# A change to a kernel

A Trainium2 kernel in raw Bass. Each change is traced through the code before it is run; then its result is given, and at the end why.

## The inputs

From the reference program:

~~~python
D_MODEL = 1024
BATCH = 1
SEQ = 512
DEPTH = 1
HEAD_DIM = 64
BLK = 128
A_GROUPS = ((128, 1), (512, 4), (2048, 16))
A_HEADS = 4
B_Q_HEADS = 8
B_KV_HEADS = 2
B_WINDOW = 128
C_HEADS = 4
N_BRANCH = 3
NUM_BUCKETS = 32
MAX_DISTANCE = max(w for w, _ in A_GROUPS)
D_FF = 4 * D_MODEL
CONV_WIDTH = 3
EPS = 1e-6
A_WIDTH = A_HEADS * HEAD_DIM
B_WIDTH = B_Q_HEADS * HEAD_DIM
C_WIDTH = C_HEADS * HEAD_DIM
B_GROUP = B_Q_HEADS // B_KV_HEADS
N_A_GROUP_HEADS = len(A_GROUPS) * A_HEADS
N_BIAS_HEADS = N_A_GROUP_HEADS + B_Q_HEADS
A_QKV_COLS = 3 * N_A_GROUP_HEADS * HEAD_DIM
B_Q_COLS = B_WIDTH
B_KV_COLS = 2 * B_KV_HEADS * HEAD_DIM
C_QKV_COLS = 3 * C_WIDTH
GATE_COLS = N_BRANCH * D_MODEL
OFF_B_Q = A_QKV_COLS
OFF_B_KV = OFF_B_Q + B_Q_COLS
OFF_C = OFF_B_KV + B_KV_COLS
OFF_GATE = OFF_C + C_QKV_COLS
IN_COLS = OFF_GATE + GATE_COLS
SCALE = HEAD_DIM ** -0.5
DEPTH_2 = 2
N_META = 16
CHUNK = 128
D_MIX = D_MODEL
RET_HEADS = 4
RET_DK = 128
RET_DV = 128
RET_THETA = 10000.0
def setup_inputs(seed=0):
    out = dict(first_inputs(seed))
    for name, value in second_inputs(seed + 1).items():
        if name != "x":
            out[name + "_2"] = value
    return out
def setup_inputs(seed=0):
    import zlib
    import numpy as np
    out = dict(_drawn_inputs(seed))
    spreads = {}
    factors = {'sinks': 4.407, 'diff_lambda_k1_2': 6.89, 'diff_lambda_k2_2': 8.0}
    for name, (base, spread) in spreads.items():
        noise = np.random.default_rng([zlib.crc32(name.encode()), seed]).standard_normal(out[name].shape)
        drawn = base * np.exp(spread * noise) if base else spread * noise
        out[name] = __import__('jax').numpy.asarray(drawn.astype(out[name].dtype))
    for name, factor in factors.items():
        out[name] = (out[name] * factor).astype(out[name].dtype)
    return out
~~~

## The kernel

This version passes the check below. Parts that the changes do not touch are left out, as marked.

~~~python
import math
from contextlib import ExitStack
import numpy as np
import concourse.bass as bass
from concourse import mybir
F32 = mybir.dt.float32
F32R = mybir.dt.float32r
ACT = mybir.ActivationFunctionType
ALU = mybir.AluOpType
AX = mybir.AxisListType
P = 128
DM = 1024
KT = DM // P
SEQ = 512
META = 16
T1, T2 = SEQ, SEQ + META
NBLK = SEQ // P
EPS = 1e-6
NEG = -1e30
HD = 64
SCALE = HD ** -0.5
# ... lines 22 to 29 left out
LAYERS = 2
FF2_TILES = 2816 // P
RQ, RK, DQ, DK, RV, DV, RG = 0, 4, 8, 12, 16, 20, 24
N_MIX = 28
# ... lines 34 to 73 left out
def program(nc, x_d, meta_d, stream_d, params_d, const1_d, const2_d, bias_lhs_d, bias_rhs_d, scratch, out_d):
    ctx = ExitStack()
    with ctx:
        def alloc(stack, name, shape, dt=F32):
            return stack.enter_context(nc.sbuf_tensor(name, shape, dt))
        def sem(name):
            return ctx.enter_context(nc.semaphore(name))
        xT = alloc(ctx, "xT", [P, KT, T2])
        h_hi = alloc(ctx, "h_hi", [P, KT, T2], F32R)
        h_lo = alloc(ctx, "h_lo", [P, KT, T2], F32R)
# ... lines 84 to 86 left out
        tmp = alloc(ctx, "tmp", [P, 4, T2])
# ... lines 88 to 91 left out
        stat = alloc(ctx, "stat", [P, 48])
# ... lines 93 to 99 left out
        neg_lam = alloc(ctx, "neg_lam", [P, LAYERS])
# ... lines 101 to 113 left out
        ident, ones, eps = par("ident"), par("ones"), par("eps")
# ... lines 115 to 145 left out
        def con2(name):
            a, n = CONST2[name]
            return const2[:, a:a + n]
# ... lines 149 to 154 left out
        with ExitStack() as s:
            f2_hi = alloc(s, "f2_hi", [P, FF2_TILES, T2], F32R)
            f2_lo = alloc(s, "f2_lo", [P, FF2_TILES, T2], F32R)
        with ExitStack() as s:
            yr_lo = alloc(s, "yr_lo", [P, RET_HEADS, T2], F32R)
            alloc(s, "mix_rk_dq", [P, DK - RK, T2])
            yd_lo = alloc(s, "yd_lo", [P, DIFF_HEADS, T2], F32R)
# ... lines 162 to 172 stand in the diff
            am = alloc(s, "am", [META, DIFF_HEADS, META])
# ... lines 174 to 180 stand in the diff
        ro_meta = alloc(ctx, "ro_meta", [META, 2, P])
        ro = tmp[:, 2:4, 0:SEQ]
        ps = ctx.enter_context(nc.psum_tensor("ps", [P, 8, 512], F32))
# ... lines 184 to 186 left out
        slot_free = [sem("slot_free0"), sem("slot_free1")]
# ... lines 188 to 194 left out
        x_new, h_hi_done, h_lo_done = sem("x_new"), sem("h_hi_done"), sem("h_lo_done")
# ... lines 196 to 212 left out
        half_a, px_free, swap_done, rope_done = sem("half_a"), sem("px_free"), sem("swap_done"), sem("rope_done")
        tanh_done, gate_done = sem("tanh_done"), sem("gate_done")
        dv_t, dv_read = sem("dv_t"), sem("dv_read")
        f_s, f_max, f_exp, f_a, f_t = sem("f_s"), sem("f_max"), sem("f_exp"), sem("f_a"), sem("f_t")
        f_read, f_o, od_read, m0_done = sem("f_read"), sem("f_o"), sem("od_read"), sem("m0_done")
        fm_s, fm_max, fm_exp, fm_a, fm_t = sem("fm_s"), sem("fm_max"), sem("fm_exp"), sem("fm_a"), sem("fm_t")
# ... lines 219 to 222 left out
        rt_done, rv_read, kd_done = sem("rt_done"), sem("rv_read"), sem("kd_done")
        sc_done, sd_done, st_done, state_done = sem("sc_done"), sem("sd_done"), sem("st_done"), sem("state_done")
        ro_done, bn_done, r_rstd_done, rn_done = sem("ro_done"), sem("bn_done"), sem("r_rstd_done"), sem("rn_done")
        rb_done, ry_done, rh_done, rl_done = sem("rb_done"), sem("ry_done"), sem("rh_done"), sem("rl_done")
# ... lines 227 to 235 left out
        def halves(ap, n):
            return ap.rearrange("p (a n) -> p a n", a=1 if n == T1 else 2)
        def bank(b, n):
            return ps[:, b:b + 1, 0:T1] if n == T1 else ps[:, b:b + 2, 0:T2 // 2]
# ... lines 240 to 315 left out
        HALF = T2 // 2
# ... lines 317 to 321 left out
        ND = len(diff_units)
        SLOT_P, SLOT_T = 4, 5
# ... lines 324 to 328 left out
        N_TB = 5
# ... lines 330 to 336 stand in the diff
                    FF1_TILES + FF2_TILES * (2 * L + which))
        def mix_base(L):
            return (U_B2 + UNITS_FF2) // 2 + UNITS_LAYER // 2 * L, (G_B2 + GROUPS_FF2) // 2 + GROUPS_LAYER // 2 * L
        block = ctx.enter_context(nc.Block())
        @block.sync
        def _(sp):
# ... lines 343 to 350 left out
            first = N_JOBS1 // 2
            for L in range(LAYERS):
# ... lines 353 to 358 left out
                first = u0 + N_MIX // 2
# ... lines 360 to 412 left out
        def _(act):
# ... lines 414 to 567 left out
            for part in range(2):
                u0 = U_FF1 + UNITS_FF1_HALF * part
                with act.Fori(0, FF1_HALF) as j:
                    jj = FF1_HALF * part + j
                    for s in range(2):
                        split_hi(*following(u0 // 2 + j, s))
                        act.wait_ge(slot_free[s], (G_FF1 + GROUPS_FF1_HALF * part) // 2 + j + 1)
                        nc.scalar.activation(cv[:, s, :], u_pad[:, s, 2:], ACT.Identity,
                                             scale=conv[:, at(jj + FF1_TILES * s), 2],
                                             bias=conv[:, at(jj + FF1_TILES * s), 3]).then_inc(tap_done, 1)
# ... lines 578 to 590 left out
            def ffn2(which, L):
                u0, g0, a0 = ffn2_base(which, L)
# ... lines 593 to 608 left out
            def mixer(L):
                u0, g0 = mix_base(L)
                def swap(p, part):
                    t = order[p]
                    ring = ringed.index(p)
                    cols, step = slice(HALF * part, HALF * (part + 1)), 32 if t >= DQ else 64
                    if p and not part:
                        act.wait_ge(half_a, (N_MIX - 1) * L + p)
# ... lines 617 to 629 left out
                def gate_tanh(p):
                    act.wait_ge(px_free, 2 * N_MIX * L + 2 * p + 2)
                    ring = ringed.index(p)
                    before = ringed[ring - 2]
                    act.wait_ge(rope_done, 32 * L + 2 * roped.index(before) + 2)
                    nc.scalar.activation(tmp[:, ring % 2, :], mix[:, order[p], :], ACT.Tanh, scale=0.5).then_inc(tanh_done, 1)
# ... lines 636 to 642 stand in the diff
                    act.wait_ge(f_max, ND * L + n + 1)
                    for m in range(2):
                        shift = stat[:, 8 + 4 * s + m:9 + 4 * s + m]
# ... lines 646 to 657 stand in the diff
                    h, b = diff_units[n]
# ... lines 659 to 665 stand in the diff
                    s = n % 2
# ... lines 667 to 674 stand in the diff
                    dst, src = yd_hi[:, h, 0:SEQ], ps[:, 5 if h == 3 else 2, :]
# ... lines 676 to 682 stand in the diff
                                         ACT.Copy).then_inc(fm_read, 1)
                def m_out():
                    act.wait_ge(fm_o, L + 1)
                    nc.scalar.activation(odm[:, :, :].rearrange("p a n -> p (a n)"), ps[0:META, 2, :], ACT.Copy)
                    for h in range(DIFF_HEADS):
                        last = nc.scalar.activation(sd[0:META, 0, h * P:(h + 1) * P], ps[0:META, 2, h * P:(h + 1) * P], ACT.Square,
                                                    scale=P ** -0.5, accum_out=m_small[:, 2, 4 + h:5 + h])
                    last.then_inc(odm_read, 1)
                def m_upper():
                    act.wait_ge(tb_done, N_TB * L + TB_AT["m"] + 1)
                    nc.scalar.activation(yd_hi[:, :, SEQ:T2], ps[:, 2, 0:DIFF_HEADS * META].rearrange("p (a n) -> p a n", n=META),
                                         ACT.Identity, scale=subw[:, L:L + 1]).then_inc(dh_done, 1)
# ... lines 695 to 701 stand in the diff
                def retention(p, point):
                    for h, stage in slot_r.get((p, point), []):
                        if stage == 1:
                            r_values(h)
                        if stage == 6:
                            r_upper(h)
                for p in range(N_MIX):
                    half, s = u0 + p // 2, p % 2
                    t, n_p, n_t = order[p], p - SLOT_P, p - SLOT_T
# ... lines 711 to 734 left out
                    if p == SLOT_TB3:
                        d_upper(3)
# ... lines 737 to 742 stand in the diff
                    for s in range(2):
                        split_hi(*following(u0 + i, s))
                        act.wait_ge(slot_free[s], g0 + i - N_MIX // 2 + 1)
                        h_upper(q, 2 * i + s - N_MIX, q + 2, T2)
                with act.Fori(N_MIX // 2, (N_MIX + KT) // 2) as i:
# ... lines 748 to 754 left out
        def _(dve):
# ... lines 756 to 977 left out
            for part in range(2):
                u0 = U_FF1 + UNITS_FF1_HALF * part
                g0 = G_FF1 + GROUPS_FF1_HALF * part
# ... lines 981 to 1001 left out
                with dve.Fori(0, KT // 2) as i:
                    for s in range(2):
# ... lines 1004 to 1008 left out
                        if part == 0:
                            V.tensor_copy(y, ps[:, 2 * s, :]).then_inc(slot_free[s], 1)
                        else:
                            V.tensor_tensor(y, y, ps[:, 2 * s, :], ALU.add).then_inc(slot_free[s], 1)
# ... lines 1013 to 1020 left out
            dve.wait_ge(const2_in, 16)
            stat_inverse(4, T2)
            def ffn2(which, L):
                u0, g0, a0 = ffn2_base(which, L)
                with dve.Fori(0, FF2_TILES) as j:
                    r = halves(rstd[:, :], T2)
                    dve.drain()
                    dve.wait_ge(unit_done, 2 * (u0 + j) + 1)
                    V.tensor_tensor(halves(tmp[:, 0, :], T2), bank(0, T2), r, ALU.mult).then_inc(slot_free[0], 1)
                    split_lo(*following(u0 + j, 0))
                    dve.wait_ge(unit_done, 2 * (u0 + j) + 2)
                    V.tensor_tensor(halves(tmp[:, 1, :], T2), bank(2, T2), r, ALU.mult).then_inc(slot_free[1], 1)
                    dve.drain()
                    dve.wait_ge(silu_done, a0 - FF1_TILES + j + 1)
                    V.tensor_tensor(tmp[:, 1, :], tmp[:, 1, :], tmp[:, 0, :], ALU.mult).then_inc(a_tmp, 1)
                    split_lo(*following(u0 + j, 1))
                    dve.wait_ge(ah_done, a0 + j + 1)
                    V.tensor_tensor(tile(f2_lo, j, T2), tmp[:, 1, :], tile(f2_hi, j, T2).bitcast(F32), ALU.subtract
                                    ).then_inc(al_done, 1)
                V.memset(sumsq[:, :], 0.0)
                q = 3 + 3 * L + 2 * which
                with dve.Fori(0, KT // 2) as i:
                    for s in range(2):
                        for n in range(3):
                            c = 3 * s + n
                            split_lo(*following(u0 + FF2_TILES + 3 * i + c // 2, c % 2))
                        dve.wait_ge(unit_done, 2 * (u0 + FF2_TILES) + 6 * i + 3 * s + 3)
                        x = tile(xT, 2 * i + s, T2)
                        V.scalar_tensor_tensor(halves(x, T2), bank(2 * s, T2), 0.5, halves(x, T2), ALU.mult, ALU.add
                                               ).then_inc(slot_free[s], 1)
                        new_x(q, 2 * i + s, x)
                dve.drain()
                dve.sem_inc(sumsq_done, 1)
                stat_inverse(q + 2, T2)
            def mixer(L):
                u0, g0 = mix_base(L)
                dmask = con2("dmask")
                decay = con2("decay").rearrange("p (h n) -> p h n", n=P)
                q_decay = con2("q_decay").rearrange("p (h n) -> p h n", n=P)
# ... lines 1060 to 1063 left out
                def evict(p, part):
                    t, cols = order[p], slice(HALF * part, HALF * (part + 1))
                    x, src = mix[:, t, cols], ps[:, px_banks(p)[part], 0:HALF]
                    if p in roped:
                        c, ring = 2 if t >= DQ else 0, ringed.index(p)
                        dve.wait_ge(swap_done, 32 * L + 2 * roped.index(p) + part + 1)
                        V.tensor_tensor(x, src, rope[:, c, cols], ALU.mult).then_inc(px_free, 1)
# ... lines 1071 to 1073 left out
                        V.tensor_tensor(x, x, swapped, ALU.add).then_inc(rope_done, 1)
                    else:
                        if p and not part:
                            dve.wait_ge(half_a, (N_MIX - 1) * L + p)
                        else:
                            dve.wait_ge(unit_done, 2 * u0 + p + 1)
                        V.tensor_tensor(x, src, rstd[:, cols], ALU.mult).then_inc(px_free, 1)
                def gate(p):
                    g = mix[:, order[p], :]
                    dve.wait_ge(tanh_done, 4 * L + order[p] - RG + 1)
                    V.scalar_tensor_tensor(g, tmp[:, ringed.index(p) % 2, :], 1.0, g, ALU.add, ALU.mult).then_inc(gate_done, 1)
                def d_max(n):
                    h, b = diff_units[n]
                    s, nk = n % 2, P * (b + 1)
                    dve.wait_ge(f_s, ND * L + n + 1)
                    end = META + nk if b < NBLK - 1 else nk
                    diag = ps[:, 3 * s:3 * s + 2, end - P:end]
# ... lines 1091 to 1122 stand in the diff
                    V.tensor_tensor(x, x, d_rstd[:, h % 2, :].unsqueeze(2).broadcast_to([P, NBLK, P]), ALU.mult
                                    ).then_inc(od_scaled, 1)
# ... lines 1125 to 1137 left out
                def m_norm():
                    dve.wait_ge(fm_exp, L + 1)
                    rec = m_small[:, 1, :]
# ... lines 1141 to 1148 left out
                    V.tensor_tensor(am[:, :, :], em[:, 0::2, :], em[:, 1::2, :], ALU.add).then_inc(fm_a, 1)
# ... lines 1150 to 1162 left out
                    return ap.unsqueeze(1).broadcast_to([P, NBLK, P])
                def r_keys(h):
# ... lines 1165 to 1171 stand in the diff
                    dve.wait_ge(sc_done, 4 * L + h + 1)
                    V.tensor_tensor(by_chunk(sd[:, s, :]), by_chunk(ps[:, b0, :]), each_chunk(decay[:, h, :]), ALU.mult)
                    V.tensor_tensor(sd_meta[:, s, :], ps[0:META, b0 + 2, 0:META], decay[0:META, h, 0:META], ALU.mult)
# ... lines 1175 to 1187 left out
                def r_stats(h):
                    s, b0 = h % 2, 3 * (h % 2)
                    dve.wait_ge(ro_done, 4 * L + h + 1)
# ... lines 1191 to 1205 left out
                def r_gated(h):
                    b0, w = 3 * (h % 2), gn_half[:, 4 * L + h:4 * L + h + 1]
                    dve.wait_ge(rb_done, 4 * L + h + 1)
                    dve.drain()
                    V.scalar_tensor_tensor(mix[:, RK + h, 0:SEQ], ps[:, b0 + 1, :], w, mix[:, RG + h, 0:SEQ], ALU.mult, ALU.mult)
                    V.scalar_tensor_tensor(mix[:, RK + h, SEQ:T2], ps[:, b0, 0:META], w, mix[:, RG + h, SEQ:T2], ALU.mult, ALU.mult
                                           ).then_inc(ry_done, 1)
                def r_lower(h):
                    dve.wait_ge(rh_done, 4 * L + h + 1)
                    V.tensor_tensor(yr_lo[:, h, :], mix[:, RK + h, :], yr_hi[:, h, :].bitcast(F32), ALU.subtract
                                    ).then_inc(rl_done, 1)
# ... lines 1217 to 1232 left out
                for p in range(N_MIX):
                    half, s = u0 + p // 2, p % 2
                    t, n_p, n_t = order[p], p - SLOT_P, p - SLOT_T
# ... lines 1236 to 1242 left out
                    if 0 <= n_p < ND:
                        d_max(n_p)
# ... lines 1245 to 1254 stand in the diff
                    if p - 1 in slot_tb or p - 1 == SLOT_TB3 - 1:
                        pass
# ... lines 1257 to 1264 left out
                    if 0 <= n_t < ND and n_t % 4 == 3:
# ... lines 1266 to 1274 stand in the diff
                q = 4 + 3 * L
                def out_pair(i):
                    for s in range(2):
# ... lines 1278 to 1284 stand in the diff
                dve.drain()
# ... lines 1286 to 1296 left out
        def _(pe):
            T = nc.tensor
            def unit(half, s, out, x_hi, x_lo, ks, n, start=True, stop=True, step=None):
                pe.wait_ge(lo_done, 2 * half + s + 1)
                for j, k in enumerate(ks):
                    if step is not None:
                        step(k)
                    for r, (w, x) in enumerate(((w_hi, x_hi), (w_hi, x_lo), (w_lo, x_hi))):
                        for p, c0, c1 in parts(n):
                            last = T.matmul(out[:, p, :], w[:, s, j * P:(j + 1) * P], x[:, k, c0:c1],
                                            start=start and j == 0 and r == 0,
                                            stop=stop and j == len(ks) - 1 and r == 2)
                last.then_inc(unit_done, 1)
# ... lines 1310 to 1316 left out
            def burst(q, r, n):
# ... lines 1318 to 1323 left out
                def step(k):
# ... lines 1325 to 1328 left out
            def streamed(q, r, n):
                def step(k):
                    if k == KT - 1:
                        sum_features(r, n)
                    pe.wait_ge(h_lo_done, KT * q + k + 1)
                return step
            step, rest = burst(0, 0, T1)
# ... lines 1336 to 1501 left out
            with pe.Fori(1, KT // 2) as i:
                for s in range(2):
                    pe.wait_ge(slot_free[s], G_OUT1 // 2 + i)
                    unit(U_OUT1 // 2 + i, s, bank(2 * s, T1), m_hi, m_lo, range(KT), T1)
            sum_features(1, T1)
            for part in range(2):
                half0 = (U_FF1 + UNITS_FF1_HALF * part) // 2
                slot0 = (G_FF1 + GROUPS_FF1_HALF * part) // 2
                def up_pair(j):
                    for s in range(2):
                        pe.wait_ge(slot_free[s], slot0 + j)
                        unit(half0 + j, s, bank(2 * s, T1), h_hi, h_lo, range(KT), T1)
                if part == 0:
                    step, rest = burst(1, 2, T1)
                    pe.wait_ge(slot_free[0], slot0)
                    unit(half0, 0, bank(0, T1), h_hi, h_lo, range(KT), T1, step=step)
                    rest()
                    pe.wait_ge(slot_free[1], slot0)
# ... lines 1520 to 1522 left out
                with pe.Fori(0, KT // 2) as i:
                    for s in range(2):
                        pe.wait_ge(slot_free[s], slot0 + FF1_HALF + i)
                        for n in range(2):
                            pe.wait_ge(al_done, FF1_HALF * part + KT * (n + 1))
                            unit(half0 + FF1_HALF + 2 * i + s, n, bank(2 * s, T1), f1_hi, f1_lo,
                                 range(KT * n, KT * (n + 1)), T1, start=n == 0, stop=n == 1)
            sum_features(3, T1)
            def first_pair(u0, g0, step, rest=None):
                pe.wait_ge(slot_free[0], g0)
                unit(u0, 0, bank(0, T2), h_hi, h_lo, range(KT), T2, step=step)
                if rest is not None:
                    rest()
                pe.wait_ge(slot_free[1], g0)
                unit(u0, 1, bank(2, T2), h_hi, h_lo, range(KT), T2)
            def ffn2(which, L):
                u0, g0, a0 = ffn2_base(which, L)
                def up_pair(j):
                    for s in range(2):
                        pe.wait_ge(slot_free[s], g0 + j)
                        unit(u0 + j, s, bank(2 * s, T2), h_hi, h_lo, range(KT), T2)
                if which == 1:
                    first_pair(u0, g0, streamed(4 + 3 * L, 6 + 3 * L, T2))
                with pe.Fori(1, FF2_TILES) as j:
                    up_pair(j)
                with pe.Fori(0, KT // 2) as i:
                    for s in range(2):
                        pe.wait_ge(slot_free[s], g0 + FF2_TILES + i)
                        for n in range(3):
                            c, ks = 3 * s + n, range(KT * n, min(KT * (n + 1), FF2_TILES))
                            pe.wait_ge(al_done, a0 + ks[-1] + 1)
                            unit(u0 + FF2_TILES + 3 * i + c // 2, c % 2, bank(2 * s, T2), f2_hi, f2_lo, ks, T2,
                                 start=n == 0, stop=n == 2)
            def mixer(L):
                u0, g0 = mix_base(L)
                def tile_ready(t):
                    p = where[t]
                    if p in roped:
                        pe.wait_ge(rope_done, 32 * L + 2 * roped.index(p) + 2)
                    else:
                        pe.wait_ge(px_free, 2 * N_MIX * L + 2 * p + 2)
                def unit_half(p, part):
                    s, half = p % 2, u0 + p // 2
                    if p >= 3:
                        pe.wait_ge(px_free, 2 * N_MIX * L + 2 * px_before(p) + part - 1)
# ... lines 1568 to 1574 left out
                def dv_transpose(h):
                    tile_ready(DV + h)
                    if h == 0:
                        pe.wait_ge(px_free, 2 * N_MIX * L + 6)
                    else:
                        pe.wait_ge(dv_read, 4 * L + h)
# ... lines 1581 to 1587 left out
                def d_products(n):
# ... lines 1589 to 1594 left out
                    else:
                        pe.wait_ge(px_free, 2 * N_MIX * L + 4 + 2 * n)
                    if b == NBLK - 1:
                        pe.wait_ge(dv_read, 4 * L + h + 1)
# ... lines 1599 to 1614 left out
                def d_transpose(n):
                    h, b = diff_units[n]
                    s = n % 2
# ... lines 1618 to 1625 stand in the diff
                    if b == 0:
                        pe.wait_ge(dv_read, 4 * L + h + 1)
                    pe.wait_ge(f_read, ND * L + n + 1)
# ... lines 1629 to 1631 left out
                    T.matmul(ps[:, 3 * s, 0:P], aT_meta[:, s, :], v_meta[:, 4 + h, :], start=False, stop=True).then_inc(f_o, 1)
                def d_back(h):
                    pe.wait_ge(od_scaled, 4 * L + h + 1)
                    pe.wait_ge(dv_read, 4 * L + min(h + 3, 4))
# ... lines 1636 to 1641 left out
                def m_products():
                    pe.wait_ge(dl_done, N_TB * L + TB_AT[1] + 1)
                    pe.wait_ge(dv_read, 4 * L + 4)
# ... lines 1645 to 1656 left out
                def m_transpose():
                    pe.wait_ge(fm_a, L + 1)
                    carry()
                    for h in range(DIFF_HEADS):
                        last = T.transpose(ps[0:META, 2, META * h:META * (h + 1)], am[:, h, :], ident[0:META, 0:META])
                    last.then_inc(fm_t, 1)
                def m_values():
# ... lines 1664 to 1670 stand in the diff
                    pe.wait_ge(dl_done, N_TB * L + TB_AT[2] + 1)
                    carry()
                    for h in range(DIFF_HEADS):
                        last = T.transpose(ps[:, 2, META * h:META * (h + 1)], odm[:, h, :], ident[0:META, 0:META])
                    last.then_inc(tb_done, 1)
                def r_transpose(h):
# ... lines 1677 to 1679 left out
                    if h < 2:
                        pe.wait_ge(od_read, ND * L + 15 + h)
# ... lines 1682 to 1690 left out
                    T.transpose(ps[0:META, b0 + 2, 0:P], mix[:, RV + h, SEQ:T2], ident).then_inc(rt_done, 1)
                def r_products(h):
                    s, b0 = h % 2, 3 * (h % 2)
                    tile_ready(RQ + h)
                    pe.wait_ge(rv_read, 4 * L + h + 1)
# ... lines 1696 to 1706 left out
                def r_values(h):
                    s, b0 = h % 2, 3 * (h % 2)
                    pe.wait_ge(sd_done, 4 * L + h + 1)
                    pe.wait_ge(state_done, 4 * L + h + 1)
                    for b in range(NBLK):
# ... lines 1712 to 1718 stand in the diff
                    for b in range(NBLK):
                        c = slice(b * P, (b + 1) * P)
                        T.transpose(ps[:, b0 + 1, c], ro[:, s, c], ident)
                    T.transpose(ps[:, b0, 0:META], ro_meta[:, s, :], ident[0:META, 0:META]).then_inc(rb_done, 1)
# ... lines 1723 to 1733 left out
                for p in range(N_MIX):
                    n_p, n_t = p - SLOT_P, p - SLOT_T
# ... lines 1736 to 1761 left out
                def out_part(i, s, ks, first=False, last_part=False):
                    pe.wait_ge(lo_done, 2 * (u0 + i) + s + 1)
                    for k in ks:
# ... lines 1765 to 1771 stand in the diff
                i0 = N_MIX // 2
# ... lines 1773 to 1789 stand in the diff
                        out_part(i, s, [4, 5, 6, 7, 0, 1, 2, 3], first=True, last_part=True)
            step, rest = burst(2, 4, T2)
            first_pair(*ffn2_base(0, 0)[:2], step, rest)
            for L in range(LAYERS):
                if L:
                    first_pair(*ffn2_base(0, L)[:2], streamed(2 + 3 * L, 4 + 3 * L, T2))
                ffn2(0, L)
                mixer(L)
                ffn2(1, L)
            sum_features(4 + 3 * LAYERS, T2)
def bucket(dist):
    exact = N_BUCKETS // 2
    nf = np.maximum(dist, 1).astype(np.float32)
    large = exact + (np.log(nf / np.float32(exact)) / np.float32(math.log(2048 / exact))
# ... lines 1804 to 1814 left out
def constants2():
    out = np.zeros((P, N_CONST2), np.float32)
    def put(name, a):
        c, n = CONST2[name]
        out[:a.shape[0], c:c + n] = a.reshape(a.shape[0], n)
# ... lines 1820 to 1823 left out
    put("cos_r", np.concatenate([np.cos(freq)] * 2))
    put("sin_r", np.concatenate([-np.sin(freq), np.sin(freq)]))
    inv = np.power(f(500000.0), -np.arange(0, 16, 2, dtype=f) / f(16)).astype(f)
    freq = (inv[:, None] * pos[None, :]).astype(f)
    cos, sin = np.ones((P, T2), f), np.zeros((P, T2), f)
    for m in range(2):
# ... lines 1830 to 1837 stand in the diff
    scale = P ** -0.5
    put("decay", np.stack([np.where(rel >= 0, np.exp(g * np.maximum(rel, 0)), 0.0) * scale for g in gamma], 1))
    put("q_decay", np.broadcast_to(np.exp(gamma[:, None] * (i + 1)), (P, RET_HEADS, P)))
    kd = np.exp(gamma[None, :] * (P - 1 - i)[:, None]) * scale
    put("k_decay", kd)
    put("k_decay_meta", kd[P - META:])
    put("dmask", np.where(i[None, :] > i[:, None], NEG, 0.0))
    return out
def kernel(**inp):
# ... lines 1847 to 1863 left out
    gate = tiles(w_in, off_gate + np.arange(3 * DM)).transpose(1, 0, 2, 3).reshape(3, KT, KT, P, P)
# ... lines 1865 to 1896 left out
    def put(name, v):
        c, n = PARAMS[name]
        params[:, c:c + n] = v.reshape(v.shape[0], n) if v.ndim > 1 else v
# ... lines 1900 to 1943 left out
~~~

## The check

Each version is built for the chip and then run in the instruction-level simulator with its race detector on. The run must end, and the outputs must be finite and agree with the reference within bounds. A version can fail by a data race, a semaphore race, a deadlock, NaN or inf, wrong values, a read of memory that it has not written, or a refusal by the build. The simulator fills memory that was never written with NaN and refuses most reads of bytes that still belong to an earlier tile. The race detector takes semaphore waits and drains, with what follows from them, as order. Queue order serves between TensorE's matmuls and transposes, except in the row-tile case below; on another engine it does not order a compute instruction's write after an earlier compute instruction's read, whatever the distance. It also counts as data races, when nothing orders them, two engines on one PSUM bank and 32-partition quadrant, reads included; two matmuls from different row tiles of one tiling mode into one bank and quadrant; and two Pool instructions in which different Q7 cores both read or both write the same 16 partitions, the cores being counted from each operand's start partition. A wait on an engine's compute instruction covers its earlier compute instructions. Most reads of SBUF or PSUM bytes last written under another tensor's name are refused, padding included.

## Change 1, to the kernel above

~~~diff
--- before.py
+++ after.py
@@ -162,11 +162,11 @@
             yr_hi = alloc(s, "yr_hi", [P, RET_HEADS, T2], F32R)
             yd_hi = alloc(s, "yd_hi", [P, DIFF_HEADS, T2], F32R)
         mix = alloc(ctx, "mix", [P, N_MIX, T2])
-        v_meta = alloc(ctx, "v_meta", [META, 8, P])
+        v_meta = alloc(ctx, "v_meta", [P, 8, P])
         rope = alloc(ctx, "rope", [P, 4, T2])
         e_prob = alloc(ctx, "e_prob", [P, 2, 2, T2])
         aT = alloc(ctx, "aT", [P, 2, SEQ])
-        aT_meta = alloc(ctx, "aT_meta", [META, 2, P])
+        aT_meta = alloc(ctx, "aT_meta", [P, 2, P])
         od = alloc(ctx, "od", [P, 2, NBLK, P])
         with ExitStack() as s:
             em = alloc(s, "em", [META, 2 * DIFF_HEADS, META])
@@ -174,7 +174,7 @@
             amT = alloc(s, "amT", [META, DIFF_HEADS, META])
             odm = alloc(s, "odm", [META, DIFF_HEADS, P])
         kd = alloc(ctx, "kd", [P, 2, 3, P])
-        kd_meta = alloc(ctx, "kd_meta", [META, 2, P])
+        kd_meta = alloc(ctx, "kd_meta", [P, 2, P])
         sd = alloc(ctx, "sd", [P, 2, SEQ])
         sd_meta = alloc(ctx, "sd_meta", [META, 2, META])
         state = alloc(ctx, "state", [P, 2, NBLK, P])
@@ -330,7 +330,7 @@
         slot_r = {(21, "a"): [(0, 1)], (22, "a"): [(0, 2)], (23, "a"): [(0, 4)], (24, "a"): [(0, 6)],
                   (22, "b"): [(1, 1)], (23, "b"): [(1, 2)], (24, "b"): [(1, 4)], (25, "b"): [(1, 6)],
                   (25, "a"): [(2, 1)], (26, "a"): [(2, 2)], (27, "a"): [(2, 4)],
-                  (26, "b"): [(3, 1)], (27, "b"): [(2, 6), (3, 2)]}
+                  (26, "b"): [(3, 1)], (27, "b"): [(3, 2)], "out": [(2, 6)]}
         def ffn2_base(which, L):
             return (U_B2 // 2 + UNITS_LAYER // 2 * L + which * (UNITS_FF2 + N_MIX + KT) // 2,
                     G_B2 // 2 + GROUPS_LAYER // 2 * L + which * (GROUPS_FF2 + KT) // 2,
@@ -636,7 +636,7 @@
                 def dv_copy(h):
                     act.wait_ge(dv_t, 4 * L + h + 1)
                     nc.scalar.activation(mix[:, DV + h, 0:SEQ], ps[:, 2, :], ACT.Copy)
-                    nc.scalar.activation(v_meta[:, 4 + h, :], ps[0:META, 5, 0:P], ACT.Copy).then_inc(dv_read, 1)
+                    nc.scalar.activation(v_meta[0:META, 4 + h, :], ps[0:META, 5, 0:P], ACT.Copy).then_inc(dv_read, 1)
                 def d_exps(n):
                     h, b = diff_units[n]
                     s, nk = n % 2, P * (b + 1)
@@ -646,12 +646,12 @@
                         total = stat[:, 16 + 4 * s + m:17 + 4 * s + m]
                         if b < NBLK - 1:
                             last = nc.scalar.activation(e_prob[:, s, m, 0:META + nk], ps[:, 3 * s + m, 0:META + nk], ACT.Exp,
-                                                        bias=shift, scale=SCALE, accum_out=total)
+                                                        bias=shift, accum_out=total)
                         else:
                             nc.scalar.activation(e_prob[:, s, m, META:T2], ps[:, 3 * s + m, :], ACT.Exp,
-                                                 bias=shift, scale=SCALE, accum_out=total)
+                                                 bias=shift, accum_out=total)
                             last = nc.scalar.activation(e_prob[:, s, m, 0:META], ps[:, 3 * s + 2, META * m:META * (m + 1)],
-                                                        ACT.Exp, bias=shift, scale=SCALE,
+                                                        ACT.Exp, bias=shift,
                                                         accum_out=stat[:, 18 + 4 * s + m:19 + 4 * s + m])
                     last.then_inc(f_exp, 1)
                 def d_copy(n):
@@ -659,7 +659,7 @@
                     s, nk = n % 2, P * (b + 1)
                     act.wait_ge(f_t, ND * L + n + 1)
                     nc.scalar.activation(aT[:, s, 0:nk], ps[:, 3 * s + 1, 0:nk], ACT.Copy)
-                    src = ps[0:META, 3 * s + 1, 3 * P:4 * P] if b < NBLK - 1 else ps[0:META, 3 * s + 2, 0:P]
+                    src = ps[:, 3 * s + 1, 3 * P:4 * P] if b < NBLK - 1 else ps[:, 3 * s + 2, 0:P]
                     nc.scalar.activation(aT_meta[:, s, :], src, ACT.Copy).then_inc(f_read, 1)
                 def d_out(n):
                     h, b = diff_units[n]
@@ -667,8 +667,8 @@
                     if h >= 2:
                         act.wait_ge(tb_done, N_TB * L + TB_AT[h - 2] + 1)
                     act.wait_ge(f_o, ND * L + n + 1)
-                    nc.scalar.activation(od[:, h % 2, b, :], ps[:, 3 * s, 0:P], ACT.Copy)
-                    nc.scalar.activation(state[:, s, 0, :], ps[:, 3 * s, 0:P], ACT.Square, scale=P ** -0.5,
+                    nc.scalar.activation(od[:, h % 2, b, :], ps[:, 3 * s, 0:P], ACT.Identity, scale=stat[:, 24 + 4 * s:25 + 4 * s])
+                    nc.scalar.activation(state[:, s, 0, :], ps[:, 3 * s, 0:P], ACT.Square, scale=stat[:, 40 + s:41 + s],
                                          accum_out=d_ssq[:, h % 2, b:b + 1]).then_inc(od_read, 1)
                 def d_upper(h):
                     act.wait_ge(tb_done, N_TB * L + TB_AT[h] + 1)
@@ -676,7 +676,7 @@
                     nc.scalar.activation(dst, src, ACT.Identity, scale=subw[:, L:L + 1]).then_inc(dh_done, 1)
                 def m_exps():
                     act.wait_ge(fm_max, L + 1)
-                    nc.scalar.activation(em[:, :, :], em[:, :, :], ACT.Exp, scale=SCALE).then_inc(fm_exp, 1)
+                    nc.scalar.activation(em[:, :, :], em[:, :, :], ACT.Exp).then_inc(fm_exp, 1)
                 def m_copy():
                     act.wait_ge(fm_t, L + 1)
                     nc.scalar.activation(amT[:, :, :].rearrange("p a n -> p (a n)"), ps[0:META, 2, 0:DIFF_HEADS * META],
@@ -695,7 +695,7 @@
                 def r_values(h):
                     act.wait_ge(rt_done, 4 * L + h + 1)
                     nc.scalar.activation(mix[:, RV + h, 0:SEQ], ps[:, 3 * (h % 2), :], ACT.Copy)
-                    nc.scalar.activation(v_meta[:, h, :], ps[0:META, 3 * (h % 2) + 2, 0:P], ACT.Copy).then_inc(rv_read, 1)
+                    nc.scalar.activation(v_meta[0:META, h, :], ps[0:META, 3 * (h % 2) + 2, 0:P], ACT.Copy).then_inc(rv_read, 1)
                 def r_upper(h):
                     act.wait_ge(ry_done, 4 * L + h + 1)
                     nc.scalar.activation(yr_hi[:, h, :], mix[:, RK + h, :], ACT.Copy).then_inc(rh_done, 1)
@@ -737,6 +737,7 @@
                     retention(p, "b")
                     if t >= RG:
                         gate_tanh(p)
+                r_upper(2)
                 r_upper(3)
                 q = 4 + 3 * L
                 def out_pair(i):
@@ -1091,32 +1092,31 @@
                     V.tensor_tensor(diag, diag, dmask.unsqueeze(1).broadcast_to([P, 2, P]), ALU.add)
                     dve.drain()
                     neg = stat[:, 8 + 4 * s:10 + 4 * s]
-                    V.tensor_reduce(neg, ps[:, 3 * s:3 * s + 2, 0:end], AX.X, ALU.max)
+                    last = V.tensor_reduce(neg, ps[:, 3 * s:3 * s + 2, 0:end], AX.X, ALU.max, negate=True)
                     if b == NBLK - 1:
                         main = stat[:, 32 + 4 * s:34 + 4 * s]
-                        V.tensor_reduce(main, ps[:, 3 * s + 2, 0:2 * META].rearrange("p (a n) -> p a n", n=META), AX.X, ALU.max)
+                        V.tensor_reduce(main, ps[:, 3 * s + 2, 0:2 * META].rearrange("p (a n) -> p a n", n=META), AX.X, ALU.max,
+                                        negate=True)
                         dve.drain()
-                        V.tensor_tensor(neg, neg, main, ALU.max)
-                    dve.drain()
-                    V.tensor_scalar(neg, neg, -SCALE, None, ALU.mult).then_inc(f_max, 1)
+                        last = V.tensor_tensor(neg, neg, main, ALU.min)
+                    last.then_inc(f_max, 1)
                 def d_norm(n):
                     h, b = diff_units[n]
                     s, nk = n % 2, P * (b + 1)
                     dve.wait_ge(f_exp, ND * L + n + 1)
-                    rec = stat[:, 24 + 4 * s:26 + 4 * s]
+                    rec, total = stat[:, 24 + 4 * s:26 + 4 * s], stat[:, 16 + 4 * s:18 + 4 * s]
                     if b == NBLK - 1:
-                        V.tensor_tensor(rec, stat[:, 16 + 4 * s:18 + 4 * s], stat[:, 18 + 4 * s:20 + 4 * s], ALU.add)
+                        V.tensor_tensor(total, total, stat[:, 18 + 4 * s:20 + 4 * s], ALU.add)
                         dve.drain()
-                        V.reciprocal(rec, rec)
-                    else:
-                        V.reciprocal(rec, stat[:, 16 + 4 * s:18 + 4 * s])
+                    V.reciprocal(rec, total)
                     dve.drain()
-                    V.tensor_tensor(rec[:, 1:2], rec[:, 1:2], neg_lam[:, L:L + 1], ALU.mult)
+                    V.tensor_scalar(stat[:, 40 + s:41 + s], rec[:, 0:1], P ** -0.5, None, ALU.mult)
+                    V.scalar_tensor_tensor(rec[:, 1:2], total[:, 0:1], neg_lam[:, L:L + 1], rec[:, 1:2], ALU.mult, ALU.mult)
                     dve.drain()
                     e0, e1 = e_prob[:, s, 0, 0:nk + META], e_prob[:, s, 1, 0:nk + META]
-                    V.tensor_scalar(e1, e1, rec[:, 1:2], None, ALU.mult)
-                    dve.drain()
-                    V.scalar_tensor_tensor(e0, e0, rec[:, 0:1], e1, ALU.mult, ALU.add).then_inc(f_a, 1)
+                    V.scalar_tensor_tensor(e0, e1, rec[:, 1:2], e0, ALU.mult, ALU.add).then_inc(f_a, 1)
+                V.memset(v_meta[:, :, :], 0.0)
+                V.memset(kd_meta[:, :, :], 0.0)
                 def d_scale(h):
                     dve.wait_ge(d_rstd_done, 4 * L + h + 1)
                     x = od[:, h % 2, :, :]
@@ -1165,7 +1165,7 @@
                     s, b1 = h % 2, 3 * (h % 2) + 1
                     dve.wait_ge(rt_done, 4 * L + h + 1)
                     V.tensor_scalar(kd[:, s, :, :], by_chunk(ps[:, b1, 0:3 * P]), con2("k_decay")[:, h:h + 1], None, ALU.mult)
-                    V.tensor_scalar(kd_meta[:, s, :], ps[0:META, b1, 3 * P:4 * P], con2("k_decay_meta")[0:META, h:h + 1], None,
+                    V.tensor_scalar(kd_meta[0:META, s, :], ps[0:META, b1, 3 * P:4 * P], con2("k_decay_meta")[0:META, h:h + 1], None,
                                     ALU.mult).then_inc(kd_done, 1)
                 def r_decay(h):
                     s, b0 = h % 2, 3 * (h % 2)
@@ -1245,10 +1245,10 @@
                     if p == SLOT_MP:
                         m_max()
                     retention(p, "a")
+                    if 0 <= n_p < ND:
+                        d_norm(n_p)
                     evict(p, 1)
                     retention_rest(p, "a")
-                    if 0 <= n_p < ND:
-                        d_norm(n_p)
                     if p == SLOT_MP:
                         m_norm()
                     split_lo(*following(half, s))
@@ -1266,9 +1266,11 @@
                         d_scale(n_t // 4)
                     if p and order[p - 1] >= RG:
                         gate(p - 1)
+                gate(N_MIX - 1)
+                r_gated(2)
                 r_stats(3)
                 r_norm(3)
-                gate(N_MIX - 1)
+                r_lower(2)
                 r_gated(3)
                 r_lower(3)
                 V.memset(sumsq[:, :], 0.0)
@@ -1278,7 +1280,7 @@
                         split_lo(*following(u0 + i, s))
                         dve.wait_ge(unit_done, 2 * (u0 + i) + s + 1)
                         x = tile(xT, 2 * i + s - N_MIX, T2)
-                        V.tensor_tensor(halves(x, T2), halves(x, T2), bank((0, 6)[s], T2), ALU.add).then_inc(slot_free[s], 1)
+                        V.tensor_tensor(halves(x, T2), halves(x, T2), bank((6, 0)[s], T2), ALU.add).then_inc(slot_free[s], 1)
                         new_x(q, 2 * i + s - N_MIX, x)
                 with dve.Fori(N_MIX // 2, (N_MIX + KT) // 2) as i:
                     out_pair(i)
@@ -1618,8 +1620,8 @@
                     pe.wait_ge(f_a, ND * L + n + 1)
                     for i in range(b + 1):
                         T.transpose(ps[:, 3 * s + 1, i * P:(i + 1) * P], e_prob[:, s, 0, META + i * P:META + (i + 1) * P], ident)
-                    dst = ps[0:META, 3 * s + 1, 3 * P:4 * P] if b < NBLK - 1 else ps[0:META, 3 * s + 2, 0:P]
-                    T.transpose(dst, e_prob[:, s, 0, 0:META], ident).then_inc(f_t, 1)
+                    dst = ps[:, 3 * s + 1, 3 * P:4 * P] if b < NBLK - 1 else ps[:, 3 * s + 2, 0:P]
+                    T.transpose(dst, e_prob[:, s, 0, 0:P], ident).then_inc(f_t, 1)
                 def d_values(n):
                     h, b = diff_units[n]
                     s = n % 2
@@ -1664,7 +1666,7 @@
                     pe.wait_ge(fm_read, L + 1)
                     carry()
                     for h in range(DIFF_HEADS):
-                        last = T.matmul(ps[0:META, 2, h * P:(h + 1) * P], amT[:, h, :], v_meta[:, 4 + h, :], start=True, stop=True)
+                        last = T.matmul(ps[0:META, 2, h * P:(h + 1) * P], amT[:, h, :], v_meta[0:META, 4 + h, :], start=True, stop=True)
                     last.then_inc(fm_o, 1)
                 def m_back():
                     pe.wait_ge(odm_scaled, L + 1)
@@ -1712,7 +1714,7 @@
                         c = slice(b * P, (b + 1) * P)
                         T.matmul(ps[:, b0 + 2, c], sd[:, s, c], mix[:, RV + h, c], start=True, stop=False)
                         T.matmul(ps[:, b0 + 2, c], mix[:, RQ + h, c], state[:, s, b, :], start=False, stop=True)
-                    T.matmul(ps[0:META, b0, 0:P], sd_meta[:, s, :], v_meta[:, h, :], start=True, stop=True).then_inc(ro_done, 1)
+                    T.matmul(ps[0:META, b0, 0:P], sd_meta[:, s, :], v_meta[0:META, h, :], start=True, stop=True).then_inc(ro_done, 1)
                 def r_back(h):
                     s, b0 = h % 2, 3 * (h % 2)
                     pe.wait_ge(rn_done, 4 * L + h + 1)
@@ -1765,7 +1767,7 @@
                         y_hi, y_lo = (yr_hi, yr_lo) if k < 4 else (yd_hi, yd_lo)
                         for r, (w, x) in enumerate(((w_hi, y_hi), (w_hi, y_lo), (w_lo, y_hi))):
                             for p, c0, c1 in parts(T2):
-                                last = T.matmul(bank((0, 6)[s], T2)[:, p, :], w[:, s, k * P:(k + 1) * P], x[:, k % 4, c0:c1],
+                                last = T.matmul(bank((6, 0)[s], T2)[:, p, :], w[:, s, k * P:(k + 1) * P], x[:, k % 4, c0:c1],
                                                 start=first and k == ks[0] and r == 0, stop=last_part and k == ks[-1] and r == 2)
                     if last_part:
                         last.then_inc(unit_done, 1)
@@ -1773,17 +1775,22 @@
                 for s in range(2):
                     pe.wait_ge(slot_free[s], g0)
                 pe.wait_ge(dl_done, N_TB * (L + 1))
+                pe.wait_ge(px_free, 2 * N_MIX * (L + 1))
+                out_part(i0, 0, range(4, 8), first=True)
+                r_back(2)
+                r_values(3)
                 pe.wait_ge(ry_done, 4 * L + 3)
-                out_part(i0, 0, range(4, 8), first=True)
-                r_values(3)
-                pe.wait_ge(px_free, 2 * N_MIX * (L + 1))
                 out_part(i0, 1, range(4, 8), first=True)
+                pe.wait_ge(rl_done, 4 * L + 2)
+                out_part(i0, 0, range(0, 2))
+                out_part(i0, 1, range(0, 2))
                 r_back(3)
                 pe.wait_ge(rl_done, 4 * L + 3)
-                out_part(i0, 0, range(0, 3))
+                out_part(i0, 0, range(2, 3))
+                out_part(i0, 1, range(2, 3))
                 pe.wait_ge(rl_done, 4 * L + 4)
                 out_part(i0, 0, range(3, 4), last_part=True)
-                out_part(i0, 1, range(0, 4), last_part=True)
+                out_part(i0, 1, range(3, 4), last_part=True)
                 with pe.Fori(i0 + 1, (N_MIX + KT) // 2) as i:
                     for s in range(2):
                         pe.wait_ge(slot_free[s], g0 + i - i0)
@@ -1830,8 +1837,9 @@
         for part, sign in ((0, -1), (1, 1)):
             rows = slice(HD * m + 32 * part, HD * m + 32 * part + 8)
             cos[rows], sin[rows] = np.cos(freq), sign * np.sin(freq)
-    put("cos_d", cos)
-    put("sin_d", sin)
+    root_scale = f(math.sqrt(SCALE))
+    put("cos_d", cos * root_scale)
+    put("sin_d", sin * root_scale)
     gamma = np.log(1.0 - 2.0 ** (-5.0 - np.arange(RET_HEADS)))
     i = np.arange(P)
     rel = i[None, :] - i[:, None]
~~~

### Trace

1. Hunks in order.
- v_meta, aT_meta and kd_meta go from 16 to 128 partitions, with the same bytes per partition.
- slot_r: stage 6 of head 2 leaves (27,"b") for a key "out".
- ACT: dv_copy and r_values write only v_meta rows 0:META. The exps drop SCALE, d_copy copies 128 partitions, and d_out scales by stat columns 24+4s and 40+s. r_upper(2) comes after the loop.
- DVE: d_max negates in its reduces, d_norm leaves probabilities unnormalised, and memsets of v_meta and kd_meta are added. d_norm moves before evict(p, 1). The tail is reordered and out_pair banks change from (0, 6) to (6, 0).
- PE: the meta transpose is full width and two matmuls slice v_meta. out_part banks swap and the output prologue is reordered.
- The cos_d and sin_d tables take a factor sqrt(SCALE).

2. Space and aliases. A [16, N] tile already reserves its bytes on all partitions, so nothing grows. em, am, amT and odm take 512+256+256+2048 = 3072 bytes, exactly the size of kd (2*3*128*4). kd_meta therefore starts past them, and m_exps does not touch its zeros. f2_hi and f2_lo take 92,928 bytes from the start of mix. v_meta lies under f2_lo, at 59,136 to 63,232, so zeros must be rewritten per layer. The memsets stand in the body of mixer(L), so both layers run them.

3. Are the memsets ordered? Before them, DVE's ffn2 has waited `unit_done` to 2*(u0+FF2_TILES)+24, which is the last PE read of f2. After them, ACT's dv_copy waits dv_t. PE's dv_transpose(0) had waited `px_free, 2 * N_MIX * L + 6`, raised by DVE after the memsets. That chain closes it.

4. Does the wide transpose read unwritten bytes? For b=0, nk=128 and the exps write columns 0:144; the read is 0:128. For b=3 both ranges are written. Rows 16..127 of aT_meta hold finite values times zero rows of v_meta. The destination banks are unchanged, and `f_read` still follows the copy.

5. Arithmetic. rec1 becomes t0*neg_lam/t1; e0 + e1*rec1, scaled by 1/t0 in d_out, gives e0/t0 + neg_lam*e1/t1. Square uses P^-0.5/t0, which matches. min(-a,-b) equals -max(a,b). Both rotated operands carry sqrt(SCALE), so their products carry SCALE, in the meta scores too.

6. Does d_norm(n) overwrite stat 24+4s or 40+s while d_out(n-2) reads it? d_norm(n) waits `f_exp` of n. By the slots, d_exps(n) is at p=n+4 and d_out(n-2) at p=n+3. The exact ACT loop lines are left out. The 40+s columns lie inside [P, 48]; other hidden users of stat cannot be checked.

7. Can the moved d_norm deadlock? It needs f_exp(n), hence f_max(n), issued earlier in the same DVE trip. In its printed `else` branch, PE's d_products(n) needs px_free 4+2n = 2p-4, i.e. evictions through p-3. No printed line there needs evict(p, 1).

8. Output prologue, L=0. PE waits px_free 56, writes banks 6 and 7 for s=0, then r_back(2) writes banks 1 and 0. r_values(3) writes banks 5 and 3. `ry_done, 4 * L + 3` then waits for r_gated(2), whose reads cover banks 1 and 0, before s=1 writes banks 0 and 1. DVE: r_gated(2), then r_stats(3) after ro_done 4, r_norm(3), r_lower(2) after rh_done 3 from r_upper(2). PE's r_back(3) needs rn_done 4, already raised without needing anything later. No cycle, and each prologue bank is released before reuse.

9. Output loop. out_part for i=15..17 waits `slot_free[s], g0 + i - i0`. s=0 uses banks 6-7 and s=1 uses banks 0-1; DVE reads `bank((6, 0)[s], T2)` and raises slot_free[s]. Writer and reader agree within the loop.

10. What follows the loop? ffn2(1, L) calls `first_pair(u0, g0, streamed(4 + 3 * L, 6 + 3 * L, T2))`. That does `pe.wait_ge(slot_free[0], g0)` and then `unit(u0, 0, bank(0, T2), ...)`. Banks 0-1 were last filled by s=1, i=17, which is feature tile 7. DVE's read of that tile raises slot_free[1], not slot_free[0]. Before the swap, bank 0 belonged to s=0, so the wait fitted.

11. Does another wait cover it? slot_free[0] at g0 counts four output groups, ending with tile 6 from bank 6. The base of ffn2(1) is the mixer's u0+18, so its first unit waits lo_done 2*(u0+18)+1. Assuming following() leads by at least one half (its body is left out), that split is issued at trip i=17, s=0, before tile 7's eviction.

12. The streamed step adds `pe.wait_ge(h_lo_done, KT * q + k + 1)`. For k=0 this asks for the first low tile only. new_x runs per tile in order 0..7, so the count KT*q+1 refers to tile 0. Only k=7 asks for the whole count, and by then k=0..6 have already written banks 0 and 1 with start=True. new_x's body is left out, but the per-k wait shows tiles released one at a time. The slot_free[1] wait comes only before the second unit, into bank(2).

13. So PE's first matmul of ffn2(1, 0) writes banks 0-1 while DVE's tensor_tensor for tile 7 may still be reading them. DVE starts that read only after PE's last unit_done, then PE goes straight on. The Trainium skill states that a TensorE write with a VectorE access to one bank and quadrant is not arbitrated and is an error, so software must order them. No printed line does. The same happens at L=1.

14. Remaining places. The start of mixer waits slot_free of both s, and ffn2's banks 0 and 2 are unchanged. The "out" key is never matched by `slot_r.get((p, point), [])`; other users are not printed.

15. Weighing. Scaling, zero padding and tail order close on printed lines, apart from the unseen ones named. The bank swap leaves the hand-over to the second feed-forward unguarded on every schedule's happens-before graph. The forecast is a data race on banks 0-1, PE write against DVE read; overwritten values would be its consequence.

Verdict before the run: it fails with a data race (chance of passing: 6 in 100).

### Result

The version failed with a data race.

~~~text
PsumBankConflict: PSUM bank conflict (core 0): DVE READ(ps) and the earlier PE WRITE(ps) both use PSUM bank 0, partitions 0-31, and nothing orders them: the earlier instruction is PE instruction #9763 and engine DVE is only synchronized with PE instructions through #9738.
Prior Instruction I-11824 :  PE Matmult wait:S[h_lo_done]>=37 out=[dt.float32@ps_set:[[4096, 128], [1, 264]]] in=[dt.float32r@h_hi_set+2112:[[4224, 128], [1, 264]], dt.float32r@w_hi_set+512:[[2048, 128], [1, 128]]] start_tensor_calc=False stop_tensor_calc=False tile_size=(128, 128) tile_position=(0, 0) 
Current Instruction I-4830 : DVE TensorTensor out=[dt.float32@xT_set:R[DVE_tmp_4837][[4224, 128], [1, 528]]] in=[dt.float32@xT_set:R[DVE_tmp_4837][[4224, 128], [1, 528]], dt.float32@ps_set:[[4096, 128], [512, 2], [1, 264]]] op=AluOpType.add  update:S[slot_free1]++1
~~~

## Trying a fix

Steps 10 to 13 found this fault. The PE matmult at `h_lo_done` 37 is k=4 of q=4 in `ffn2(1, 0)`; the DVE TensorTensor that raises `slot_free1` is its unordered reader on bank 0. The first unit must also wait for `slot_free[1]`.

~~~diff
--- before.py
+++ after.py
@@ -1545,4 +1545,5 @@
                         unit(u0 + j, s, bank(2 * s, T2), h_hi, h_lo, range(KT), T2)
                 if which == 1:
+                    pe.wait_ge(slot_free[1], g0)
                     first_pair(u0, g0, streamed(4 + 3 * L, 6 + 3 * L, T2))
                 with pe.Fori(1, FF2_TILES) as j:
~~~

At g0 the count on `slot_free[1]` includes tile 7's read of banks 0 and 1, so the first unit follows it in both layers. A deadlock is unlikely: the message shows DVE synchronized only through PE #9738, and #9763 is the 25th matmul after it, the first of k=4, so that read needs nothing from this unit. Wrong values or a fault hidden in the second layer remain the smaller risk. Chance of passing: 90 in 100.

The patched version passed the check.

The run confirms that the wait orders the first unit's writes after tile 7's read, and that the rest passes the check in both layers; it was not run on a chip. This cures the fault and keeps the bank swap. It gives up the overlap of k=0 to 6 with that read. The wait could also stand in `first_pair`, where calls that do not need it would inherit it. The 25 matmuls assume that no other PE instruction is counted between.

## Why change 1 failed

The deciding rule is that two engines may not touch one PSUM bank and 32-partition quadrant with nothing ordering them. It stands in the check and in the Trainium skill's PSUM page. Before the change, s=0 held banks 0-1, so the printed wait on `slot_free[0]` followed their last reader.

The hazard is real on a chip: that page says colliding accesses are not arbitrated and raise an error, and the k=0 matmul can overwrite data still unread (not run).

The trace in hindsight. Steps 10 to 13 decided it. The recounts hold: 3072 bytes for both em-to-odm and kd, 92,928 bytes of f2, v_meta at 59,136 to 63,232, 24 in the unit_done wait, 2p-4 in px_free. Step 12 errs in a detail: `start=start and j == 0 and r == 0` gives start=True to k=0 alone, and the message's matmul shows start_tensor_calc=False. Step 13 gives the first matmul banks 0-1, but one matmul's `out[:, p, :]` is one bank; the unit as a whole fills both. Step 14 places the wait on both slot_free at the start of mixer, but the printed one stands before the output prologue, and the lines that open the mixer are partly left out. The forecast rests on none of these. Step 6 placed d_exps and d_out by slots whose loop lines are left out; step 11 assumed the lead of following(), and step 12 leaned on an unseen new_x. The failing run settles that those waits did not order the read. It stopped in the first layer, so the claim for L=1 was not shown separately. The patched version's pass bears out the scaling, zero padding and tail order that step 15 counted as closed.

To carry over. When PSUM banks are exchanged between two slot semaphores, check the first user of each bank after the loop: it must be ordered after the bank's last reader, by a wait on the semaphore which that reader now raises or by another chain that covers it.
